# A change to a kernel

A Trainium2 kernel in Tile. Each change is traced through the code before it is run; then its result is given, and at the end why.

## The inputs

From the reference program:

~~~python
D_MODEL = 1024
BATCH = 1
SEQ = 512
DEPTH = 2
DEC_BATCH = 8
DEC_SEQ = 16
PAST_LEN = 128
CHUNK = 64
N_MIXERS = 2
N_RET_LAYERS = (DEPTH + 1) // 2
N_SGU_LAYERS = DEPTH // 2
RET_HEADS = 4
RET_DK = D_MODEL // RET_HEADS
RET_DV = 2 * RET_DK
RET_QK = RET_HEADS * RET_DK
RET_V = RET_HEADS * RET_DV
ROPE_BASE = 10000.0
SGU_CHUNK = 128
SGU_GROUPS = 4
SGU_D = 3 * D_MODEL
SGU_DG = SGU_D // SGU_GROUPS
FFN_D = 2816
CONV_W = 3
EPS = 1e-6
kernel_name = "hybrid_retention_sgu_convffn_stream_step"
_first_inputs = setup_inputs
_narrow_inputs = setup_inputs
~~~

The reference program's inputs, by name, type and shape:

~~~text
x_prompt: float32 [1, 512, 1024]
x_sample: float32 [8, 16, 1024]
state_ret: float32 [1, 8, 4, 256, 512]
state_ffn_conv: float32 [2, 8, 2, 5632]
c_prompt: float32 [1, 1024]
c_sample: float32 [8, 1024]
w_ada: float32 [2, 1024, 6144]
b_ada: float32 [2, 6144]
norm_mix_g: float32 [2, 1024]
norm_ffn_g: float32 [2, 1024]
ret_w_in: float32 [1, 1024, 6144]
ret_gn_g: float32 [1, 2048]
ret_w_out: float32 [1, 2048, 1024]
sgu_w_in: float32 [1, 1024, 6144]
sgu_ln_g: float32 [1, 3072]
sgu_ln_b: float32 [1, 3072]
sgu_w_s: float32 [1, 4, 128, 128]
sgu_b_s: float32 [1, 4, 128]
sgu_w_out: float32 [1, 3072, 1024]
ffn_w_up: float32 [2, 1024, 5632]
ffn_conv_w: float32 [2, 3, 5632]
ffn_conv_b: float32 [2, 5632]
ffn_w_down: float32 [2, 2816, 1024]
final_g: float32 [1024]
~~~

## The kernel

This version passes the check below. Parts that the changes do not touch are left out, as marked.

~~~python
from contextlib import ExitStack
import numpy as np
import concourse.bacc as bacc
import concourse.bass as bass
import concourse.tile as tile
from concourse import mybir
from concourse.bass_utils import run_bass_kernel_spmd
from concourse.masks import make_identity
F32 = mybir.dt.float32
F32R = mybir.dt.float32r
I32 = mybir.dt.int32
ACT = mybir.ActivationFunctionType
ALU = mybir.AluOpType
PSUM = bass.MemoryType.PSUM
DRAM = bass.MemoryType.DRAM
D = 1024
KD = 8
SEQ = 512
NB = 8
T = 16
NA, NBH = 384, 256
R = 640
NSEQ = 9
HEADS = 4
DK, DV = 256, 512
SGU = 3072
FFN = 2816
NF = 22
EPS = 1e-6
CH = 64
class Trunk:
    def __init__(self, ctx, tc, io):
        self.tc, self.nc, self.io, self.ctx = tc, tc.nc, io, ctx
        self.const = ctx.enter_context(tc.tile_pool(name="const", bufs=1))
        self.xp = ctx.enter_context(tc.tile_pool(name="xp", bufs=1))
        self.wp = ctx.enter_context(tc.tile_pool(name="wp", bufs=4))
        self.hp = ctx.enter_context(tc.tile_pool(name="hp", bufs=16))
        self.tp = ctx.enter_context(tc.tile_pool(name="tp", bufs=2))
        self.ps = ctx.enter_context(tc.tile_pool(name="ps", bufs=6, space=PSUM))
        self.todo = []
        self.ahead = []
        self.acc = [None, None]
        self.rate = 1
        self.rates = []
        self.dr = ctx.enter_context(tc.tile_pool(name="dr", bufs=2, space=DRAM))
    def bank(self, name="pb"):
        return self.ps.tile([128, 512], F32, tag="b", name=name, bufs=6)
    def sbank(self, name="sb"):
        return self.ps.tile([128, 512], F32, tag="s", name=name, bufs=2)
    def mm(self, out, l, r, start, stop):
        self.last_mm = self.nc.tensor.matmul(out, l, r, start=start, stop=stop).ins
    def split_w(self, src, kt, cols, eng=None):
        n = kt * cols
        self.trickle(self.rates.pop(0) if self.rates else self.rate)
        raw = self.ahead.pop(0) if self.ahead else self.load_w(src, kt, cols)
        hi = self.wp.tile([128, 1024], F32R, tag="wh", name="wh")
        lo = self.wp.tile([128, 1024], F32R, tag="wl", name="wl")
        self.nc.scalar.copy(hi[:, :n], raw[:, :n])
        (eng or self.nc.vector).tensor_tensor(lo[:, :n], raw[:, :n], hi[:, :n].bitcast(F32), op=ALU.subtract)
        v = lambda t: t[:, :n].rearrange("p (k c) -> p k c", k=kt)
        return v(hi), v(lo)
    def load_w(self, src, kt, cols):
        n = kt * cols
        raw = self.wp.tile([128, 1024], F32, tag="wr", name="wr", bufs=3)
        self.nc.sync.dma_start(
            raw[:, :n].rearrange("p (k c) -> p k c", k=kt), src.rearrange("(k p) c -> p k c", p=128)
        )
        return raw
    def preload(self, src, kt, cols):
        self.ahead.append(self.load_w(src, kt, cols))
    def w8(self, w, c0, cols=256):
        out = []
        for kh in range(2):
            hi, lo = self.split_w(w[kh * 512:(kh + 1) * 512, c0:c0 + cols], 4, cols)
            out += [(hi[:, k], lo[:, k]) for k in range(4)]
        return out
    def rstd(self, out, v, n):
        nc, p = self.nc, self.tp
        sh = p.tile([128, n], I32, tag="rs0", name="rs0")
        nc.vector.tensor_scalar(sh, v.bitcast(I32), 1, None, op0=ALU.logical_shift_right)
        sd = p.tile([128, n], I32, tag="rs1", name="rs1")
        nc.vector.tensor_scalar(sd, sh, -1, 0x5F3759DF, op0=ALU.mult, op1=ALU.add)
        c = sd.bitcast(F32)
        for i in range(3):
            a = p.tile([128, n], F32, tag="rsa", name="rsa")
            nc.vector.tensor_tensor(a, c, c, op=ALU.mult)
            b = p.tile([128, n], F32, tag="rsb", name="rsb")
            nc.vector.scalar_tensor_tensor(b, a, -0.5, v, op0=ALU.mult, op1=ALU.mult)
            o = out if i == 2 else p.tile([128, n], F32, tag=f"rsc{i}", name="rsc")
            nc.vector.scalar_tensor_tensor(o, b, 1.5, c, op0=ALU.add, op1=ALU.mult)
            c = o
    def mm3(self, out, w, h, start, stop):
        self.mm(out, w[0], h[0], start, False)
        self.mm(out, w[0], h[1], False, False)
        self.mm(out, w[1], h[0], False, stop)
    def mm3_ws(self, pA, pB, w, h, start, stop):
        whi, wlo = w
        hAh, hAl, hBh, hBl = h
        self.mm(pA, whi, hAh, start, False)
        self.mm(pB, whi, hBh, start, False)
        self.mm(pA, whi, hAl, False, False)
        self.mm(pB, whi, hBl, False, False)
        self.mm(pA, wlo, hAh, False, stop)
        self.mm(pB, wlo, hBh, False, stop)
    def setup(self):
        nc, io, const = self.nc, self.io, self.const
        self.ident = const.tile([128, 128], F32, name="ident")
        make_identity(nc, self.ident)
        self.ones = const.tile([128, 128], F32, name="ones")
        nc.vector.memset(self.ones, 1.0)
        self.xA = [self.xp.tile([128, NA], F32, name=f"xA{d}") for d in range(KD)]
        self.xB = [self.xp.tile([128, NBH], F32, name=f"xB{d}") for d in range(KD)]
        self.mod = [const.tile([128, 48, NSEQ], F32, name=f"mod{l}") for l in range(2)]
        self.sT = const.tile([128, KD, 32], F32, name="sT")
# ... lines 115 to 128 left out
        self.vec = const.tile([128, nt * 128], F32, name="vec")
        self.vcol = {}
        with self.tc.tile_pool(name="setup", bufs=1, reuse_waits="tile") as sp:
            crow = sp.tile([32, D], F32, name="crow")
# ... lines 133 to 135 left out
            vr = [sp.tile([128, 128], F32, name=f"vr{i}") for i in range(nt)]
            if total % 128:
                nc.gpsimd.memset(vr[-1], 0.0)
            r0 = 0
            for names, src, each in rows:
# ... lines 141 to 144 left out
                while done < n:
                    t, p0 = divmod(r0 + done, 128)
                    m = min(n - done, 128 - p0)
                    nc.gpsimd.dma_start(
                        vr[t][p0:p0 + m, :],
                        src[done * 128:(done + m) * 128].rearrange("(r c) -> r c", c=128),
# ... lines 151 to 153 left out
            xr = [sp.tile([128, D], F32, name=f"xr{b}") for b in range(5)]
            def load_x(b):
                src = io["x_prompt"][0, b * 128:(b + 1) * 128, :] if b < 4 else io["x_sample"].rearrange("b t d -> (b t) d")
                nc.sync.dma_start(xr[b], src)
            def turn_x(half):
                for d in range(KD):
                    pb = self.bank()
                    b0, nb = ((0, 3), (3, 2))[half]
                    for b in range(nb):
                        nc.tensor.transpose(pb[:, b * 128:(b + 1) * 128], xr[b0 + b][:, d * 128:(d + 1) * 128], self.ident)
                    if half == 0:
                        nc.vector.tensor_copy(self.xA[d], pb[:, :NA])
                    else:
                        nc.scalar.copy(self.xB[d], pb[:, :NBH])
                    self.square(half, d, half == 0)
            for b in range(3):
                load_x(b)
            nc.scalar.activation(crow, crow, ACT.Silu)
            pb = self.sbank()
            for k in range(KD):
                nc.tensor.transpose(pb[:, k * 32:(k + 1) * 32], crow[:, k * 128:(k + 1) * 128], self.ident[:32, :32])
            nc.vector.tensor_copy(self.sT.rearrange("p k s -> p (k s)"), pb[:, :256])
            def turn_vec(i):
                pb = self.sbank()
                nc.tensor.transpose(pb[:, :128], vr[i], self.ident)
                nc.vector.tensor_copy(self.vec[:, i * 128:(i + 1) * 128], pb[:, :128])
            turn_x(0)
            w = io["ret_w_in"][0]
            ws = [[], []]
            first = []
            def lazy(dp):
                if dp == 1:
                    for i in range(2):
                        self.preload(w[0:512, i * D:i * D + 256], 4, 256)
                    load_x(3)
                    load_x(4)
                if dp == 2:
                    turn_x(1)
                    self.preload(w[512:1024, 0:256], 4, 256)
                if dp == 0:
                    turn_vec(0)
                self.ada_pair(dp, sp)
            def after(h, d0):
                if d0 % 4 == 0:
                    for i in range(2):
                        hi, lo = self.split_w(w[d0 * 128:(d0 + 4) * 128, i * D:i * D + 256], 4, 256, nc.gpsimd if d0 == 0 else None)
                        ws[i] += [(hi[:, k], lo[:, k]) for k in range(4)]
                if not first:
                    first.extend(self.bank("pA") for _ in range(4))
                for k in (d0, d0 + 1):
                    for j in range(4):
                        whi, wlo = ws[j // 2][k]
                        s = slice(j % 2 * 128, (j % 2 + 1) * 128)
                        self.mm3(first[j][:, :NA], (whi[:, s], wlo[:, s]), h[k][0:2], k == 0, k == KD - 1)
                if d0 == 4:
                    with self.tc.issue_after(self.last_mm):
                        for i in range(1, nt):
                            turn_vec(i)
            h, emit = self.norm(0, 0, lazy, after)
            emit(0)
            self.first = (ws, [first[0:2], first[2:4]])
            emit(1)
            return h
    def ada_pair(self, dp, pool):
        nc, io = self.nc, self.io
        pb = self.bank("pada")
        for part, j0 in enumerate((8 + 2 * dp, 2 * dp)):
            raw = pool.tile([128, KD, 256], F32, tag="wide", name="wide", bufs=4)
            nc.sync.dma_start(raw, io["w_ada"][0, :, j0 * 128:(j0 + 2) * 128].rearrange("(k p) c -> p k c", p=128))
            for k in range(KD):
                v = raw[:, k].rearrange("p (j c q) -> p j c q", c=4, q=32)
                for c in range(4):
                    nc.tensor.matmul(
                        pb[32 * c:32 * c + 32, part * 64:(part + 1) * 64], self.sT[:, k, :], v[:, :, c, :],
                        start=(k == 0 and part == 0), stop=(k == KD - 1 and part == 1), skip_group_check=True,
                    )
        sb = self.tp.tile([128, 128], F32, tag="t2", name="adas", bufs=3)
        nc.scalar.copy(sb, pb[:, :128])
        tr = self.tp.tile([128, 4, 32], F32, tag="t2", name="adat", bufs=3)
        nc.vector.transpose(tr.rearrange("p j s -> p (j s)"), sb)
        for part, j0 in enumerate((8 + 2 * dp, 2 * dp)):
            nc.vector.tensor_tensor(
                self.mod[0][:, j0:j0 + 2, :], tr[:, 2 * part:2 * part + 2, 0:NSEQ],
                self.col("ba0", j0, 2).unsqueeze(2).to_broadcast([128, 2, NSEQ]), op=ALU.add,
            )
    def col(self, name, i, n=1):
        c = self.vcol[name] + i
        return self.vec[:, c:c + n]
    def ada(self, l, m):
        nc, io = self.nc, self.io
        box = []
        def step(k, hf):
            if not box:
                box.append(self.bank("pada"))
            mult(box[0], load(k, hf), k, hf)
        def load(k, hf):
            raw = self.wp.tile([128, 1024], F32, tag="wr", name="wa", bufs=3)
            c0 = m * 2048 + hf * 1024
            nc.sync.dma_start(raw, io["w_ada"][l, k * 128:(k + 1) * 128, c0:c0 + 1024])
            return raw
        def mult(pb, raw, k, hf):
# ... lines 255 to 260 left out
            if k == KD - 1 and hf == 1:
                sb = self.tp.tile([128, 512], F32, tag="t2", name="adas", bufs=3)
                nc.scalar.copy(sb, pb)
                tr = self.tp.tile([128, 16, 32], F32, tag="t2", name="adat", bufs=3)
# ... lines 265 to 272 left out
    def trickle(self, n):
        for _ in range(min(n, len(self.todo))):
            self.todo.pop(0)()
    def square(self, half, d, quick=False):
        nc = self.nc
        x = (self.xA, self.xB)[half][d]
        n = (NA, NBH)[half]
        if d == 0:
            self.acc[half] = self.tp.tile([128, n], F32, tag=f"acc{half}", name="acc", bufs=1)
            nc.scalar.activation(self.acc[half], x, ACT.Square)
            return
        sq = self.hp.tile([128, n], F32, tag="h1", name="sq") if half else self.tp.tile([128, n], F32, tag="n", name="sq", bufs=4)
        nc.scalar.activation(sq[:, :n], x, ACT.Square)
        eng = nc.vector if d == KD - 1 or quick else nc.gpsimd
        eng.tensor_tensor(self.acc[half], self.acc[half], sq[:, :n], op=ALU.add)
    def norm_rstd(self, half):
        nc = self.nc
        nb = (3, 2)[half]
        acc = self.acc[half]
        pb = self.sbank("pss")
        for b in range(nb):
            self.mm(pb[:, 2 * b:2 * b + 2], acc[:, b * 128:(b + 1) * 128], self.ones[:, 0:2], True, True)
        v = self.tp.tile([128, nb], F32, tag="nv", name="nv")
        nc.vector.tensor_scalar(
            v, pb[:, 0:2 * nb].rearrange("p (b two) -> p b two", two=2)[:, :, 0], 1.0 / D, EPS, op0=ALU.mult, op1=ALU.add
        )
        rs = self.tp.tile([128, nb], F32, tag="nrs", name="nrs")
        self.rstd(rs, v, nb)
        return rs, nb
    def norm(self, l, which, lazy=None, after=None):
        nc = self.nc
        g = self.col(f"{'nm' if which == 0 else 'nf'}{l}", 0, 8)
        base = 24 * which
        mod = self.mod[l]
        res = [[None] * 4 for _ in range(KD)]
        Am = self.tp.tile([128, KD, NSEQ], F32, tag="Am", name="Am")
        def scale(d0, n):
            nc.vector.scalar_tensor_tensor(
                Am[:, d0:d0 + n], mod[:, base + 8 + d0:base + 8 + d0 + n, :], 1.0,
                g[:, d0:d0 + n].unsqueeze(2).to_broadcast([128, n, NSEQ]), op0=ALU.add, op1=ALU.mult,
            )
        if lazy is None:
            scale(0, KD)
        sh = lambda d: mod[:, base + d, :]
        early = {}
        def ready(half):
            rs, nb = self.norm_rstd(half)
            dg = self.tp.tile([128, 3, 128], F32, tag="t2", name="dg", bufs=3)
            nc.vector.tensor_tensor(
                dg[:, :nb, :],
                self.ident.unsqueeze(1).to_broadcast([128, nb, 128]),
                rs.unsqueeze(2).to_broadcast([128, nb, 128]),
                op=ALU.mult,
            )
            early[half] = dg, nb
        def spread(half):
            dg, nb = early[half]
            n = nb * 128
            pr = self.sbank("pR")
            self.mm(pr[:, :n], self.ones, dg[:, :nb, :].rearrange("p b c -> p (b c)"), True, True)
            early[half] = nb, n, pr
        def emit(half):
            if half not in early:
                ready(half)
            if len(early[half]) == 2:
                spread(half)
            nb, n, pr = early[half]
            for d in range(KD):
                if lazy is not None and half == 0 and d % 2 == 0:
                    lazy(d // 2)
                    scale(d, 2)
                    if d == 6:
                        ready(1)
                    if d:
                        after(res, d - 2)
                x = (self.xA if half == 0 else self.xB)[d]
                u = self.tp.tile([128, NA], F32, tag="n", name="nu", bufs=4)
                nc.vector.tensor_tensor(u[:, :n], pr[:, :n], x, op=ALU.mult)
                f = self.tp.tile([128, NA], F32, tag="n", name="nf", bufs=4)
                Ad, Bd = Am[:, d, 0:1], sh(d)[:, 0:1]
                on_dve = half == 0 and d in (0, 2, 5, 7)
                npm = NA if half == 0 else 128
                if on_dve:
                    nc.vector.tensor_scalar(f[:, :npm], u[:, :npm], Ad, Bd, op0=ALU.mult, op1=ALU.add)
                else:
                    nc.scalar.activation(f[:, :npm], u[:, :npm], ACT.Identity, bias=Bd, scale=Ad)
                if half == 1:
                    us = u[:, 128:256].rearrange("p (b t) -> p b t", t=T)
                    fs = f[:, 128:256].rearrange("p (b t) -> p b t", t=T)
                    bc = lambda a: a[:, 1:NSEQ].unsqueeze(2).to_broadcast([128, NB, T])
                    eng = nc.vector if d in (0, 4) else nc.gpsimd
                    eng.tensor_tensor(us, us, bc(Am[:, d]), op=ALU.mult)
                    eng.tensor_tensor(fs, us, bc(sh(d)), op=ALU.add)
                hi = self.hp.tile([128, n], F32R, tag=f"h{half}", name="hi")
                lo = self.hp.tile([128, n], F32R, tag=f"h{half}", name="lo")
                nc.scalar.copy(hi, f[:, :n])
                eng = nc.vector if half == 1 or d in (0, 5) else nc.gpsimd
                eng.tensor_tensor(lo, f[:, :n], hi.bitcast(F32), op=ALU.subtract)
                res[d][2 * half] = hi
                res[d][2 * half + 1] = lo
                if after is not None and half == 0 and d == 7:
                    spread(1)
                    after(res, 6)
        return res, emit
    def residual(self, l, gbase, d, pA, pB, final):
        self.residual_a(l, gbase, d, pA, final)
        self.residual_b(l, gbase, d, pB, final)
    def residual_a(self, l, gbase, d, pA, final=True):
        g = self.mod[l][:, gbase + d, :]
        self.nc.vector.scalar_tensor_tensor(self.xA[d], pA[:, :NA], g[:, 0:1], self.xA[d], op0=ALU.mult, op1=ALU.add)
        if final:
            self.square(0, d)
    def residual_b(self, l, gbase, d, pB, final=True):
# ... lines 386 to 390 left out
        t = self.tp.tile([128, 128], F32, tag="rest", name="rest", bufs=1)
# ... lines 392 to 400 left out
    def hrow(self, h, k, rb):
        if rb < 3:
            return h[k][0][:, rb * 128:(rb + 1) * 128], h[k][1][:, rb * 128:(rb + 1) * 128]
        return h[k][2][:, (rb - 3) * 128:(rb - 2) * 128], h[k][3][:, (rb - 3) * 128:(rb - 2) * 128]
    def proj_rows(self, h, w, rb):
        pb = self.bank("prow")
        for k in range(KD):
            hh, hl = self.hrow(h, k, rb)
            whi, wlo = w[k]
            self.mm(pb[:, :256], hh, whi, k == 0, False)
            self.mm(pb[:, :256], hh, wlo, False, False)
            self.mm(pb[:, :256], hl, whi, False, k == KD - 1)
        return pb
    def proj_cols(self, h, w, i):
        pA, pB = self.bank("pA"), self.bank("pB")
        for k in range(KD):
            whi, wlo = w[k]
            s = slice(i * 128, (i + 1) * 128)
            self.mm3_ws(pA[:, :NA], pB[:, :NBH], (whi[:, s], wlo[:, s]), h[k], k == 0, k == KD - 1)
        return pA, pB
    def proj_half(self, h, w, i, half):
        n = (NA, NBH)[half]
        pb = self.bank(("pA", "pB")[half])
        s = slice(i * 128, (i + 1) * 128)
        for k in range(KD):
            whi, wlo = w[k]
            self.mm3(pb[:, :n], (whi[:, s], wlo[:, s]), h[k][2 * half:2 * half + 2], k == 0, k == KD - 1)
        return pb
    def proj_set(self, h, ws, split):
        tiles = [(w, i) for w in ws for i in range(2)]
        if not split:
            return [self.proj_cols(h, w, i) for w, i in tiles]
        return [[self.proj_half(h, w, i, half) for w, i in tiles] for half in range(2)]
    def retention(self, l, h, mid):
        nc, io = self.nc, self.io
        with ExitStack() as ctx:
            rp = ctx.enter_context(self.tc.tile_pool(name="rp", bufs=1, reuse_waits="tile"))
            cos = rp.tile([128, R], F32, name="cos")
            sin = rp.tile([128, R], F32, name="sin")
            kdt = rp.tile([128, HEADS, 5], F32, name="kdt")
            qdt = rp.tile([128, HEADS, T], F32, name="qdt")
# ... lines 442 to 445 left out
            qd = rp.tile([128, 2, NB, 32], F32, name="qd")
# ... lines 447 to 464 left out
    def ret_first(self, h):
        out = []
        ws, pa = self.first
        for p in pa:
            r = [self.rp.tile([128, R], F32, tag="qk", name="qk", bufs=4) for _ in range(2)]
            self.rotate(r, p, 0)
            out.append(r)
        for w, r in zip(ws, out):
            self.rotate(r, [self.proj_half(h, w, i, 1) for i in range(2)], 1)
        return out
    def ret_qk(self, h, base, hd):
        w = self.w8(self.io["ret_w_in"][0], base + hd * DK)
        p1 = self.proj_cols(h, w, 0)
        p2 = self.proj_cols(h, w, 1)
        r = [self.rp.tile([128, R], F32, tag="qk", name="qk", bufs=4) for _ in range(2)]
        for hf in range(2):
            self.rotate(r, (p1[hf], p2[hf]), hf)
        return r
    def rotate(self, r, p, hf):
        nc = self.nc
        c0, n = ((0, NA), (NA, NBH))[hf]
        a, b = p[0][:, :n], p[1][:, :n]
        cs, sn = self.cos[:, c0:c0 + n], self.sin[:, c0:c0 + n]
        for dst, x, y, op in ((r[0], cs, sn, ALU.subtract), (r[1], sn, cs, ALU.add)):
            t0 = self.tp.tile([128, NA], F32, tag="n", name="rt", bufs=4)[:, :n]
            t1 = self.tp.tile([128, NA], F32, tag="n", name="rt", bufs=4)[:, :n]
            nc.vector.tensor_tensor(t0, a, x, op=ALU.mult)
            nc.vector.tensor_tensor(t1, b, y, op=ALU.mult)
            nc.gpsimd.tensor_tensor(dst[:, c0:c0 + n], t0, t1, op=op)
    def ret_v(self, h, hd, between):
        nc, rp = self.nc, self.rp
        big = rp.tile([128, 10 * DV], F32R, tag="vy", name="v", bufs=1)
# ... lines 497 to 508 left out
    def ret_probs(self, hd, dtab, pb, n, c0):
        nc, rp = self.nc, self.rp
        pr = self.tp.tile([128, SEQ], F32, tag="t2", name="pr", bufs=3)
        ph = self.tp.tile([128, SEQ], F32R, tag="t2", name="ph", bufs=3)
        pl = self.tp.tile([128, SEQ], F32R, tag="t2", name="pl", bufs=3)
        nc.vector.tensor_tensor(pr[:, :n], pb[:, :n], dtab[:, c0:c0 + n], op=ALU.mult)
        nc.scalar.copy(ph[:, :n], pr[:, :n])
        nc.vector.tensor_tensor(pl[:, :n], pr[:, :n], ph[:, :n].bitcast(F32), op=ALU.subtract)
        return ph, pl
    def ret_keys(self, hd, k, dt, sk):
        nc, rp = self.nc, self.rp
        khi = rp.tile([128, 5, 128], F32R, tag="kd", name="khi", bufs=2)
        klo = rp.tile([128, 5, 128], F32R, tag="kd", name="klo", bufs=2)
        for half, nb in ((4, 1), (0, 4)):
# ... lines 523 to 537 left out
    def ret_prep(self, hd, qk):
        nc, io, rp = self.nc, self.io, self.rp
        q, k = qk
        dtab = rp.tile([128, R], F32, tag="dtab", name="dtab", bufs=1)
# ... lines 542 to 551 left out
        sk = self.dr.tile([2, NB, 3, T, 128], F32, tag="sk", name="sk")
        return dtab, probs, sk, self.ret_keys(hd, k, 0, sk)
    def ret_inner(self, hd, qk, v, prep):
# ... lines 555 to 558 left out
        o = [rp.tile([128, DV], F32, tag="o", name="o", bufs=5) for _ in range(5)]
        sv = self.dr.tile([NB, 3, T, DV], F32, tag="sv", name="sv")
# ... lines 561 to 566 left out
        for dt in range(2):
# ... lines 568 to 574 left out
            so = self.tp.tile([128, DV], F32, tag="t2", name="so", bufs=3)
# ... lines 576 to 580 left out
        for rnd in range(4):
# ... lines 582 to 586 left out
            for pair in range(2):
                t = rp.tile([128, 2, DV], F32, tag="s0", name="s0", bufs=3)
                nc.sync.dma_start(t, part(io["state_ret"], pair))
                s0.append(t)
            def read_state(i):
                return nc.tensor.matmul(
                    pos[32 * i:32 * i + 32, :], self.qd[:, dt, 2 * i + par, :], s0[i // 2][:, i % 2], start=False,
                    stop=True, skip_group_check=True,
                ).ins
# ... lines 596 to 615 left out
            if dt == 0:
                stt = rp.tile([112, 2, DK + DV], F32R, tag="st", name="st", bufs=1)
# ... lines 618 to 623 left out
            for sq in range(2):
                pbs = [self.sbank("psn") for _ in range(2)]
                self.mm(pbs[1], st[1][:, sq, dt * 128:(dt + 1) * 128], st[1][:, sq, DK:], True, True)
                for ins in free:
                    self.tc.add_manual_dep(
# ... lines 629 to 645 left out
    def group_norm(self, o, r0, nr):
        nc, rp = self.nc, self.rp
        mv = rp.tile([128, 3, 2], F32, tag="mv", name="mv", bufs=2)
        for i in range(nr):
            st6 = rp.tile([128, 6], F32, tag="st6", name="st6", bufs=2)
            nc.vector.bn_stats(st6, o[r0 + i])
            nc.vector.bn_aggr(mv[:, i], st6)
        vv = rp.tile([128, nr], F32, tag="gv", name="gv", bufs=2)
        nc.vector.tensor_scalar(vv, mv[:, :nr, 1], EPS, None, op0=ALU.add)
        rs = rp.tile([128, nr], F32, tag="grs", name="grs", bufs=2)
# ... lines 656 to 660 left out
    def ret_gate(self, h, hd, o, last):
# ... lines 662 to 667 left out
        for n, (e, rb) in enumerate(order):
# ... lines 669 to 671 left out
            if n < 3:
                if n == 0:
                    more = self.tp.tile([128, 2 * NF * 18], F32, tag="cs", name="sgs", bufs=1)
                sg = more[:, n * 256:(n + 1) * 256]
            elif n < 5:
                sg = self.tp.tile([128, (NA, NBH)[n - 3]], F32, tag=f"acc{n - 3}", name="sga", bufs=1)[:, :256]
            else:
                sg = rp.tile([128, 256], F32, tag="sg", name="sg", bufs=3)
# ... lines 680 to 683 left out
    def ret_turn(self, hd, o):
        nc, rp = self.nc, self.rp
        big = rp.tile([128, 8, R], F32R, tag="vy", name="yT", bufs=1)
        yT = [[None] * 4 for _ in range(4)]
        def turn(hf):
            b0, nb = ((0, 3), (3, 2))[hf]
            n = nb * 128
            c0 = b0 * 128
            for ft in range(4):
                gn = self.col("gn", hd * 4 + ft)
                pt = self.sbank("pyT")
                for b in range(nb):
                    nc.tensor.transpose(pt[:, b * 128:(b + 1) * 128], o[b0 + b][:, ft * 128:(ft + 1) * 128], self.ident)
                yh, yl = big[:, 2 * ft, c0:c0 + n], big[:, 2 * ft + 1, c0:c0 + n]
                nc.scalar.activation(yh, pt[:, :n], ACT.Copy, scale=gn)
                nc.vector.scalar_tensor_tensor(
                    yl, pt[:, :n], gn, yh.bitcast(F32), op0=ALU.mult, op1=ALU.subtract
                )
                yT[ft][2 * hf:2 * hf + 2] = [yh, yl]
        return yT, turn
    def ret_out(self, l, hd, yT, turn, mid):
        w_out = self.io["ret_w_out"][0]
        wp = lambda dp: self.split_w(w_out[hd * DV:(hd + 1) * DV, dp * 256:(dp + 1) * 256], 4, 256)
        if mid is None:
            for dp in range(4):
                whi, wlo = wp(dp)
                for i in range(2):
                    pA, pB = self.bank("pxA"), self.bank("pxB")
                    s = slice(i * 128, (i + 1) * 128)
                    for ft in range(4):
                        self.mm3_ws(pA[:, :NA], pB[:, :NBH], (whi[:, ft, s], wlo[:, ft, s]), yT[ft], ft == 0, ft == 3)
                    self.residual(l, 16, 2 * dp + i, pA, pB, False)
            return
        ws = [wp(dp) for dp in range(4)]
        for hf, fin in ((0, self.residual_a), (1, self.residual_b)):
            n = (NA, NBH)[hf]
            for d in range(KD):
                whi, wlo = ws[d // 2]
                s = slice(d % 2 * 128, (d % 2 + 1) * 128)
                pb = self.bank(("pxA", "pxB")[hf])
                for ft in range(4):
                    self.mm3(pb[:, :n], (whi[:, ft, s], wlo[:, ft, s]), yT[ft][2 * hf:2 * hf + 2], ft == 0, ft == 3)
                fin(l, 16, d, pb)
            if hf == 0:
                turn(1)
                mid()
    def down(self, l, gbase, w, tiles, mid):
        nk = len(tiles)
        def parts(kk, halves):
            out = []
            for hf in halves:
                c0, n = ((0, NA), (NA, NBH))[hf]
                hi = self.hp.tile([128, n], F32R, tag=f"h{hf}", name="ghi")
                lo = self.hp.tile([128, n], F32R, tag=f"h{hf}", name="glo")
                src = tiles[kk][:, c0:c0 + n]
                self.nc.scalar.copy(hi, src)
                self.nc.vector.tensor_tensor(lo, src, hi.bitcast(F32), op=ALU.subtract)
                out += [hi, lo]
            return out
        for d0, nd in ((0, 2), (2, 3), (5, 3)):
            acc = [(self.bank("dA"), self.bank("dB")) for _ in range(nd)]
            kt = 4 if nd == 2 else 2
            blocks = [(k0, min(kt, nk - k0)) for k0 in range(0, nk, kt)]
            tail = blocks[-4:] if d0 == 5 else []
            for k0, kn in blocks[:len(blocks) - len(tail)]:
                whi, wlo = self.split_w(w[k0 * 128:(k0 + kn) * 128, d0 * 128:(d0 + nd) * 128], kn, nd * 128)
                ops = [parts(k0 + i, (0, 1)) for i in range(kn)]
                last = k0 + kn == nk
                order = [(i, d) for i in range(kn) for d in range(nd)]
                if last:
                    order = [(i, d) for d in range(nd) for i in range(kn)]
                for i, d in order:
                    s = slice(d * 128, (d + 1) * 128)
                    pA, pB = acc[d]
                    self.mm3_ws(
                        pA[:, :NA], pB[:, :NBH], (whi[:, i, s], wlo[:, i, s]), ops[i], k0 + i == 0, k0 + i == nk - 1
                    )
                    if k0 + i == nk - 1:
                        self.residual(l, gbase, d0 + d, pA, pB, True)
            if not tail:
                continue
            held = []
            for k0, kn in tail:
                whi, wlo = self.split_w(w[k0 * 128:(k0 + kn) * 128, d0 * 128:(d0 + nd) * 128], kn, nd * 128)
                for i in range(kn):
                    held.append((k0 + i, whi[:, i], wlo[:, i], parts(k0 + i, (0, 1))))
            for hf, fin in ((0, self.residual_a), (1, self.residual_b)):
                n = (NA, NBH)[hf]
                head, end = held[:-2], held[-2:]
                order = [(x, d) for x in head for d in range(nd)] + [(x, d) for d in range(nd) for x in end]
                for (kk, whi, wlo, p), d in order:
                    s = slice(d * 128, (d + 1) * 128)
                    self.mm3(acc[d][hf][:, :n], (whi[:, s], wlo[:, s]), p[2 * hf:2 * hf + 2], False, kk == nk - 1)
                    if kk == nk - 1:
                        fin(l, gbase, d0 + d, acc[d][hf])
                if hf == 0:
                    mid()
    def conv_buf(self, f, pool, stT):
        nc = self.nc
        b = pool.tile([128, 2 + SEQ + NB * (T + 2)], F32, tag="up", name="up", bufs=4)
        bs = b[:, 2 + SEQ:].rearrange("p (b t) -> p b t", t=T + 2)
        nc.gpsimd.memset(b[:, 0:2], 0.0)
        nc.gpsimd.tensor_copy(bs[:, :, 0:2], stT[:, f, :].rearrange("p (b t) -> p b t", t=2))
        return b
    def conv_a(self, l, f, pA, b, c):
        nc = self.nc
        nc.scalar.copy(b[:, 2:2 + NA], pA[:, :NA])
        nc.scalar.activation(c[:, :NA], pA[:, :NA], ACT.Identity, bias=self.col(f"cb{l}", f), scale=self.col(f"cw{l}2", f))
    def conv_b(self, l, f, pB, b, c, cs):
        nc = self.nc
        bs = b[:, 2 + SEQ:].rearrange("p (b t) -> p b t", t=T + 2)
        nc.scalar.copy(b[:, 2 + NA:2 + SEQ], pB[:, :128])
        nc.scalar.copy(bs[:, :, 2:], pB[:, 128:256].rearrange("p (b t) -> p b t", t=T))
        nc.scalar.activation(c[:, NA:], pB[:, :NBH], ACT.Identity, bias=self.col(f"cb{l}", f), scale=self.col(f"cw{l}2", f))
        cp, cq = c[:, :SEQ], c[:, SEQ:].rearrange("p (b t) -> p b t", t=T)
        for j in (1, 0):
            wj = self.col(f"cw{l}{j}", f)
            nc.vector.scalar_tensor_tensor(cp, b[:, j:j + SEQ], wj, cp, op0=ALU.mult, op1=ALU.add)
            nc.vector.scalar_tensor_tensor(cq, bs[:, :, j:j + T], wj, cq, op0=ALU.mult, op1=ALU.add)
        nc.gpsimd.tensor_copy(cs[0][:, f, :].rearrange("p (b t) -> p b t", t=2), bs[:, :, T:T + 2])
        nc.gpsimd.tensor_copy(cs[1][:, f, :], b[:, SEQ:SEQ + 2])
    def ffn(self, l, h, emit, mid):
        nc, io = self.nc, self.io
        w_up, w_down = io["ffn_w_up"][l], io["ffn_w_down"][l]
        emit(1)
        w_head = [self.w8(w_up, 0), self.w8(w_up, FFN)]
        head = [self.bank("pA") for _ in range(4)]
        for k in range(KD):
            for j in range(4):
# ... lines 813 to 815 left out
        with self.tc.tile_pool(name="fp", bufs=1, reuse_waits="tile") as fp:
            stT = fp.tile([128, 2 * NF, 16], F32, name="stT")
            cs = self.tp.tile([128, 2 * NF * 18], F32, tag="cs", name="cs", bufs=1)
            cs = (cs[:, :704].rearrange("p (f c) -> p f c", c=16), cs[:, 704:].rearrange("p (f c) -> p f c", c=2))
            src = io["state_ffn_conv"][l].rearrange("b t (f p) -> f (b t) p", p=128)
            sr = fp.tile([128, 6, 128], F32, name="sr")
# ... lines 822 to 831 left out
            for c in range(NF // 2):
                fs = [2 * c, 2 * c + 1, NF + 2 * c, NF + 2 * c + 1]
                dst = [fp.tile([128, R], F32, tag="g", name="g", bufs=NF) for _ in range(2)]
                g += dst
                dst = dst + [fp.tile([128, R], F32, tag="cv", name="cv", bufs=2) for _ in range(2)]
                def done(j):
                    if j < 2:
                        nc.scalar.activation(dst[j], dst[j], ACT.Silu)
                    else:
                        nc.gpsimd.tensor_tensor(dst[j - 2], dst[j - 2], dst[j], op=ALU.mult)
# ... lines 842 to 861 left out
    def conv_out(self, l):
# ... lines 863 to 866 left out
        for s, f0, nf in [(0, i, min(8, 2 * NF - i)) for i in range(0, 2 * NF, 8)] + [(1, 0, 2 * NF)]:
# ... lines 868 to 871 left out
            co = self.tp.tile([128, 128], F32, tag="t2", name="co", bufs=3)
            nc.vector.tensor_copy(co[:n], pb[:n, :128])
            nc.sync.dma_start(dst[s][f0:f0 + nf], co[:n])
    def sgu(self, l, h, emit, mid):
        nc, io = self.nc, self.io
        w_in, w_out = io["sgu_w_in"][0], io["sgu_w_out"][0]
        GR = 4
# ... lines 879 to 881 left out
        for i in range(2):
            for k in range(KD):
                for rb in range(3):
                    hh, hl = self.hrow(h, k, rb)
                    whi, wlo = w_head[i][k]
                    for n, (a, b) in enumerate(((hh, whi), (hh, wlo), (hl, whi))):
                        nc.tensor.matmul(
                            head[rb][:, i * 256:(i + 1) * 256], a, b, start=(k == i == n == 0),
                            stop=(k == KD - 1 and i == 1 and n == 2), skip_group_check=True,
                        )
        with self.tc.tile_pool(name="gp", bufs=1, reuse_waits="tile") as gp:
            wr = self.tp.tile([128, GR, 128], F32, tag="t2", name="wsr", bufs=3)
            nc.sync.dma_start(wr, io["sgu_w_s"][0].rearrange("g p s -> p g s"))
            nc.gpsimd.memset(wr[0:CH, :, CH:], 0.0)
            wT = gp.tile([128, GR, 256], F32, name="wT")
            nc.gpsimd.memset(wT[:, :, 128:], 0.0)
            pb = self.sbank("pws")
            for g in range(GR):
# ... lines 900 to 905 left out
            BS = gp.tile([128, GR, 128], F32, name="BS")
            nc.sync.dma_start(BS, io["sgu_b_s"][0].partition_broadcast(128))
            NC = SGU // 256
            stats = self.tp.tile([128, 2 * NF * 18], F32, tag="cs", name="stats", bufs=1)
            stats = stats[:, :5 * 2 * NC * 6].rearrange("p (r c s) -> p r c s", r=5, s=6)
            v = []
            for c in range(0, NC, 2):
                vt = [[gp.tile([128, 5, 128], F32, tag="vy", name="vt", bufs=2 * NC + 1) for _ in range(2)] for _ in range(2)]
# ... lines 914 to 917 left out
                for i, rb in order:
                    if c and rb == 0:
                        w = self.w8(w_in, SGU + (c + i) * 256)
                    if c == 0 and rb < 3:
                        pb = head[rb][:, i * 256:(i + 1) * 256]
                    else:
                        pb = self.proj_rows(h, ws[i] if c == 0 else w, rb)
                    for j in range(2):
                        nc.scalar.activation(vt[i][j][:, rb, :], pb[:, j * 128:(j + 1) * 128], ACT.Gelu_apprx_tanh)
                        nc.vector.bn_stats(stats[:, rb, 2 * (c + i) + j, :], vt[i][j][:, rb, :])
                v += vt
            mv = gp.tile([128, 5, 2], F32, name="mvs")
            for rb in range(5):
                nc.vector.bn_aggr(mv[:, rb], stats[:, rb].rearrange("p c s -> p (c s)"))
            vv = gp.tile([128, 5], F32, name="vvs")
            nc.vector.tensor_scalar(vv, mv[:, :, 1], EPS, None, op0=ALU.add)
            rs = gp.tile([128, 5], F32, name="rss")
            self.rstd(rs, vv, 5)
            shift = gp.tile([128, 1], F32, name="shift")
            nc.vector.scalar_tensor_tensor(shift, mv[:, 4, 0:1], -1.0, rs[:, 4:5], op0=ALU.mult, op1=ALU.mult)
            ys = []
            box = {}
            def scaled(g):
                wg = self.tp.tile([128, 4, 128], F32, tag="t2", name="wg", bufs=3)
                nc.vector.tensor_tensor(
                    wg, wT[:, g, 0:128].unsqueeze(1).to_broadcast([128, 4, 128]),
                    rs[:, 0:4].unsqueeze(2).to_broadcast([128, 4, 128]), op=ALU.mult,
                )
                ws = gp.tile([128, 128], F32, tag="ws", name="ws", bufs=2)
                nc.vector.tensor_tensor(ws, wT[:, g, 128:256], rs[:, 4:5].to_broadcast([128, 128]), op=ALU.mult)
                box[g] = [wg[:, i] for i in range(4)] + [ws]
            def tables(g):
                wg = box[g]
                MW = gp.tile([128, R + 256], F32, tag="MW", name="MW", bufs=1)
                pm = [self.sbank("pm") for _ in range(2)]
                for rb in range(5):
                    self.mm(
                        pm[rb // 3][:, rb % 3 * 128:(rb % 3 + 1) * 128], mv[:, rb, 0:1].to_broadcast([128, 128]),
                        wg[rb], True, True,
                    )
                self.mm(pm[1][:, 256:], self.ones, wT[:, g, :], True, True)
                nc.scalar.copy(MW[:, :NA], pm[0][:, :NA])
                nc.scalar.copy(MW[:, NA:], pm[1])
                box["t"] = wg, MW[:, :R], MW[:, R:]
            def product(ft):
                c, i = divmod(ft, 2)
                if i == 0:
                    self.w_u = self.w8(w_in, c * 256)
                pA, pB = self.proj_cols(h, self.w_u, i)
                u = gp.tile([128, R], F32, tag="vy", name="u", bufs=2 * NC + 1)
                nc.scalar.activation(u[:, :NA], pA[:, :NA], ACT.Gelu_apprx_tanh)
                nc.scalar.activation(u[:, NA:], pB[:, :NBH], ACT.Gelu_apprx_tanh)
                return u
            def rows_out(ft):
                cs = slice(ft * 128, (ft + 1) * 128)
                vs = gp.tile([128, 128], F32, tag="vs", name="vs", bufs=2)
                t2 = gp.tile([128, 2, 128], F32, tag="lgb", name="lgb", bufs=1)
                lgb, lbb = t2[:, 0], t2[:, 1]
                nc.sync.dma_start(lgb, io["sgu_ln_g"][0, cs].partition_broadcast(128))
                nc.sync.dma_start(lbb, io["sgu_ln_b"][0, cs].partition_broadcast(128))
                nc.scalar.activation(vs, v[ft // 2][ft % 2][:, 4, :], ACT.Identity, bias=shift, scale=rs[:, 4:5])
                nc.gpsimd.tensor_tensor(vs, vs, lgb, op=ALU.mult)
                nc.gpsimd.tensor_tensor(vs, vs, lbb, op=ALU.add)
                nc.sync.dma_start(io["sgu_v"].rearrange("n b t c -> (n b t) c")[:, cs], vs)
            def mix(ft, u):
                g = ft // 6
                wg, M, W1 = box["t"]
                vt = v[ft // 2][ft % 2]
                lg, lb = self.col("lg", ft), self.col("lb", ft)
                bs = BS[:, g, :]
                e1 = gp.tile([128, 256], F32, tag="e1", name="e1", bufs=1)
                nc.gpsimd.tensor_scalar(e1, W1, lb, None, op0=ALU.mult)
                nc.gpsimd.tensor_tensor(e1[:, :128], e1[:, :128], bs, op=ALU.add)
                es = e1[:, 128:256].rearrange("p (b t) -> p b t", t=T)
                nc.gpsimd.tensor_tensor(es, es, bs[:, 0:T].unsqueeze(1).to_broadcast([128, NB, T]), op=ALU.add)
                mA, mB = self.sbank("mA"), self.sbank("mB")
                for rb in range(5):
                    dst = mA[:, rb * 128:(rb + 1) * 128] if rb < 3 else mB[:, (rb - 3) * 128:(rb - 2) * 128]
                    self.mm(dst, vt[:, rb, :], wg[rb], True, True)
                ma = self.tp.tile([128, NA], F32, tag="n", name="ma", bufs=4)
                mb = self.tp.tile([128, NA], F32, tag="n", name="mb", bufs=4)
                nc.vector.tensor_tensor(ma, mA[:, :NA], M[:, :NA], op=ALU.subtract)
                nc.vector.tensor_tensor(mb[:, :NBH], mB[:, :NBH], M[:, NA:], op=ALU.subtract)
                m3 = ma.rearrange("p (b c) -> p b c", c=128)
                nc.vector.scalar_tensor_tensor(
                    m3, m3, lg, e1[:, :128].unsqueeze(1).to_broadcast([128, 3, 128]), op0=ALU.mult, op1=ALU.add
                )
                nc.vector.tensor_tensor(u[:, :NA], u[:, :NA], ma, op=ALU.mult)
                nc.vector.scalar_tensor_tensor(mb[:, :NBH], mb[:, :NBH], lg, e1, op0=ALU.mult, op1=ALU.add)
                nc.vector.tensor_tensor(u[:, NA:], u[:, NA:], mb[:, :NBH], op=ALU.mult)
                rows_out(ft)
                ys.append(u)
            scaled(0)
            tables(0)
            pend = None
            for ft in range(2 * NC):
                cur = product(ft)
                if pend is not None:
                    mix(ft - 1, pend)
                    if ft % 6 == 2 and ft < 18:
                        scaled(ft // 6 + 1)
                    if ft % 6 == 0:
                        tables(ft // 6)
                pend = cur
            mix(2 * NC - 1, pend)
            self.down(l, 16, w_out, ys, mid)
    def final(self, half):
        nc, io = self.nc, self.io
        nb = (3, 2)[half]
        rs = self.norm_rstd(half)[0]
        xs = []
        for d in range(KD):
            t = self.hp.tile([128, nb * 128], F32, tag=f"h{half}", name="xs")
            nc.scalar.activation(t, (self.xA if half == 0 else self.xB)[d], ACT.Copy, scale=self.col("fg", d))
            xs.append(t)
        for q in range(2):
            for b in range(nb):
# ... lines 1035 to 1037 left out
                if half and b:
                    yo = self.wp.tile([128, 1024], F32, tag="wr", name="yo", bufs=3)[:, :512]
                else:
                    yo = self.tp.tile([128, 512], F32, tag="t2", name="yo", bufs=3)
# ... lines 1042 to 1054 left out
        def follow(l, which):
            def mid():
                if l == 2:
                    self.final(0)
                    return
                nxt[:] = self.norm(l, which)
                nxt[1](0)
            return mid
# ... lines 1063 to 1068 left out
def _tables():
    f = np.float32
    half = DK // 2
    inv = np.power(f(10000.0), -np.arange(half, dtype=f) / f(half)).astype(f)
    pos = np.concatenate([np.arange(SEQ, dtype=f), np.tile(f(128) + np.arange(T, dtype=f), NB)])
# ... lines 1074 to 1096 left out
_OUT = [
# ... lines 1098 to 1101 left out
def kernel(**inputs):
    nc = bacc.Bacc("TRN2", target_bir_lowering=False, num_devices=1)
    arrays, io = {}, {}
    for name, a in list(inputs.items()) + list(_tables().items()):
        a = np.ascontiguousarray(a)
        arrays[f"in_{name}"] = a
        io[name] = nc.dram_tensor(f"in_{name}", a.shape, mybir.dt.from_np(a.dtype), kind="ExternalInput").ap()
    for name, shape in _OUT:
        io[name] = nc.dram_tensor(f"out_{name}", shape, F32, kind="ExternalOutput").ap()
# ... lines 1111 to 1116 left out
~~~

## The check

Each version is built for the chip and then run in the instruction-level simulator with its race detector on. The run must end, and the outputs must be finite and agree with the reference within bounds. A version can fail by a data race, a semaphore race, a deadlock, NaN or inf, wrong values, a read of memory that it has not written, or a refusal by the build. The simulator fills memory that was never written with NaN and refuses most reads of bytes that still belong to an earlier tile. Tile gives a tile its slot at its first write; tiles of one tag take their slots in the order in which the code first writes them, while other ready work may be reordered; a deadlock over slots is found when the kernel is built.

## Change 1, to the kernel above

~~~diff
--- before.py
+++ after.py
@@ -56,7 +56,9 @@
         hi = self.wp.tile([128, 1024], F32R, tag="wh", name="wh")
         lo = self.wp.tile([128, 1024], F32R, tag="wl", name="wl")
         self.nc.scalar.copy(hi[:, :n], raw[:, :n])
-        (eng or self.nc.vector).tensor_tensor(lo[:, :n], raw[:, :n], hi[:, :n].bitcast(F32), op=ALU.subtract)
+        self.last_split = (eng or self.nc.vector).tensor_tensor(
+            lo[:, :n], raw[:, :n], hi[:, :n].bitcast(F32), op=ALU.subtract
+        ).ins
         v = lambda t: t[:, :n].rearrange("p (k c) -> p k c", k=kt)
         return v(hi), v(lo)
     def load_w(self, src, kt, cols):
@@ -177,6 +179,7 @@
                 pb = self.sbank()
                 nc.tensor.transpose(pb[:, :128], vr[i], self.ident)
                 nc.vector.tensor_copy(self.vec[:, i * 128:(i + 1) * 128], pb[:, :128])
+            turn_vec(0)
             turn_x(0)
             w = io["ret_w_in"][0]
             ws = [[], []]
@@ -190,13 +193,17 @@
                 if dp == 2:
                     turn_x(1)
                     self.preload(w[512:1024, 0:256], 4, 256)
-                if dp == 0:
-                    turn_vec(0)
                 self.ada_pair(dp, sp)
             def after(h, d0):
                 if d0 % 4 == 0:
                     for i in range(2):
-                        hi, lo = self.split_w(w[d0 * 128:(d0 + 4) * 128, i * D:i * D + 256], 4, 256, nc.gpsimd if d0 == 0 else None)
+                        hi, lo = self.split_w(w[d0 * 128:(d0 + 4) * 128, i * D:i * D + 256], 4, 256, nc.gpsimd if d0 == 0 and i else None)
+                        if d0 == 0:
+                            dep = mybir.DependencyClass.Sync if i else mybir.DependencyClass.NoSync
+                            self.tc.add_manual_dep(
+                                self.last_split, self.last_dg.name,
+                                mybir.DependencyInfo(dep, mybir.DependencyReason.DATA), reason="rstd first",
+                            )
                         ws[i] += [(hi[:, k], lo[:, k]) for k in range(4)]
                 if not first:
                     first.extend(self.bank("pA") for _ in range(4))
@@ -318,12 +325,12 @@
         def ready(half):
             rs, nb = self.norm_rstd(half)
             dg = self.tp.tile([128, 3, 128], F32, tag="t2", name="dg", bufs=3)
-            nc.vector.tensor_tensor(
+            self.last_dg = nc.vector.tensor_tensor(
                 dg[:, :nb, :],
                 self.ident.unsqueeze(1).to_broadcast([128, nb, 128]),
                 rs.unsqueeze(2).to_broadcast([128, nb, 128]),
                 op=ALU.mult,
-            )
+            ).ins
             early[half] = dg, nb
         def spread(half):
             dg, nb = early[half]
@@ -740,6 +747,7 @@
                 self.nc.vector.tensor_tensor(lo, src, hi.bitcast(F32), op=ALU.subtract)
                 out += [hi, lo]
             return out
+        squares = []
         for d0, nd in ((0, 2), (2, 3), (5, 3)):
             acc = [(self.bank("dA"), self.bank("dB")) for _ in range(nd)]
             kt = 4 if nd == 2 else 2
@@ -759,7 +767,12 @@
                         pA[:, :NA], pB[:, :NBH], (whi[:, i, s], wlo[:, i, s]), ops[i], k0 + i == 0, k0 + i == nk - 1
                     )
                     if k0 + i == nk - 1:
-                        self.residual(l, gbase, d0 + d, pA, pB, True)
+                        self.residual(l, gbase, d0 + d, pA, pB, False)
+                        squares += [(0, d0 + d), (1, d0 + d)]
+                if not last and squares:
+                    for half, d in squares:
+                        self.square(half, d)
+                    squares = []
             if not tail:
                 continue
             held = []
@@ -966,7 +979,7 @@
                 pA, pB = self.proj_cols(h, self.w_u, i)
                 u = gp.tile([128, R], F32, tag="vy", name="u", bufs=2 * NC + 1)
                 nc.scalar.activation(u[:, :NA], pA[:, :NA], ACT.Gelu_apprx_tanh)
-                nc.scalar.activation(u[:, NA:], pB[:, :NBH], ACT.Gelu_apprx_tanh)
+                self.u_act = nc.scalar.activation(u[:, NA:], pB[:, :NBH], ACT.Gelu_apprx_tanh).ins
                 return u
             def rows_out(ft):
                 cs = slice(ft * 128, (ft + 1) * 128)
@@ -975,7 +988,8 @@
                 lgb, lbb = t2[:, 0], t2[:, 1]
                 nc.sync.dma_start(lgb, io["sgu_ln_g"][0, cs].partition_broadcast(128))
                 nc.sync.dma_start(lbb, io["sgu_ln_b"][0, cs].partition_broadcast(128))
-                nc.scalar.activation(vs, v[ft // 2][ft % 2][:, 4, :], ACT.Identity, bias=shift, scale=rs[:, 4:5])
+                with self.tc.issue_after(self.u_act):
+                    nc.scalar.activation(vs, v[ft // 2][ft % 2][:, 4, :], ACT.Identity, bias=shift, scale=rs[:, 4:5])
                 nc.gpsimd.tensor_tensor(vs, vs, lgb, op=ALU.mult)
                 nc.gpsimd.tensor_tensor(vs, vs, lbb, op=ALU.add)
                 nc.sync.dma_start(io["sgu_v"].rearrange("n b t c -> (n b t) c")[:, cs], vs)
~~~

### Trace

1. Hunks in order.
   - `split_w` stores the `lo` subtract as `self.last_split`; tags `wh`, `wl`, `wr` are unchanged.
   - `turn_vec(0)` moves ahead of `turn_x(0)`; it touches PSUM tag `s` and `self.vec[:, 0:128]`.
   - `lazy` loses that call.
   - `after`: at `d0 == 0` the i=0 split moves from GpSimd to VectorE, and both splits get a manual edge to `self.last_dg`.
   - `ready` stores the `dg` multiply as `self.last_dg`.
   - `down`: residuals of groups (0,2) and (2,3) run with `final=False`; `squares` holds (half, d) pairs and issues them after the next non-last block. Tags `acc0`, `acc1`, `n`, `h1`.
   - `product` stores the second GELU as `self.u_act`.
   - `rows_out` wraps the `vs` activation in `issue_after(self.u_act)`. Tags `vy` (25 slots) and `vs` (2).

2. `turn_vec(0)`. It reads `vr[0]`, loaded by `nc.gpsimd.dma_start(vr[t][p0:p0 + m, :], ...)` (the rest of the fill is partly left out), and `self.ident`, built at the top of `setup`. Both writers are traced before the new place. The readers of `self.vec` come later: the `ba0` add in `ada_pair` is reached inside `lazy(0)`, and `scale(d, 2)` follows it. Moving the writer earlier keeps it before every printed reader. Bank tag `s` has 2 slots, and the PSUM tile is released by the `tensor_copy`. No wait is lost.

3. Is `self.last_dg` bound before `after` reads it? `emit(0)` calls `ready(0)` first because `half not in early`. At d=0 there is no `after`; at d=2 `after(res, 0)` runs, so `last_dg` is the multiply of half 0. `ready(1)` rebinds it only at d=6, after the `d0 == 0` use. Bound, and to the intended instruction.

4. Do those two edges close a circle? The arguments are the dependent instruction and the name of the one it depends on; the reason "rstd first" fits that: the split follows `dg`. `dg` needs `rs`, which needs `acc[0]` and `xA`, all written in `turn_x(0)`. None of them needs a `wl` tile or the split. The i=0 edge joins two VectorE instructions, so `NoSync` only orders the queue, and no data passes along it. The i=1 edge crosses from VectorE to GpSimd and uses `Sync`. The operands of the i=0 subtract are SBUF tiles starting at partition 0, legal on VectorE. The data waits on `raw` and `hi` remain tile dependencies. No circle here.

5. `down`, with nk=22 (`ffn`) or 24 (`sgu`).
   - Group (0,2), kt=4: for nk=22 the blocks start at 0,4,...,20. `squares` is empty until block 20, which is `last`; it becomes (0,0),(1,0),(0,1),(1,1). `not last` is false, so nothing is issued yet.
   - Group (2,3), kt=2: block 0 is not last, so the four squares are issued; d=0 allocates `acc` before d=1 adds to it. Its last block collects d=2,3,4.
   - Group (5,3): tail is 4 blocks, leaving 7 (nk=22) or 8 (nk=24). Block 0 issues d=2,3,4. The tail handles d=5,6,7 through `residual_a`/`residual_b` with `final=True`.
   So `acc[0]` holds all eight before `mid()` reads it, in order 0 to 7, and the pending list ends empty. How `residual_b` uses `final` is left out in part; `ret_out` already passes False there.

6. Can the deferred squares starve a tag? `sq` for half 1 takes an `h1` slot out of 16. At the flush point the block's `parts` took 4 `h1` tiles, released by matmuls that do not need `sq`. `sq` needs only `xB`, whose residual precedes it, and is freed by the `acc` add. The tail later holds 8 x 2 = 16 `h1` tiles, but the flush is traced before the tail, so those squares take their slots first. Half 0 uses `n`, 4 slots, freed likewise. No block found in this hunk.

7. The `vy` tag in `sgu`. `NC = SGU // 256` = 12, so `bufs=2 * NC + 1` = 25. The `vt` loop runs c = 0,2,4,6,8,10, with 2 x 2 tiles each: 24 slots. Every `vt` is read later in `mix(ft)` as `vt = v[ft // 2][ft % 2]`, and `u` shares the tag. So 1 slot is free when the product loop starts.

8. Loop by hand.
   - ft=0: `product(0)` writes u0 into slot 25. `pend` is None, so `mix` does not run. u0 stays live, since `ys` carries it to `down`.
   - ft=1: `product(1)` allocates u1, the 26th tile. Its first write is `nc.scalar.activation(u[:, :NA], pA[:, :NA], ...)`, which needs a released slot. `self.u_act` becomes the second activation of u1. Then `mix(0, u0)` runs.
   Which tile can be released for u1? v[0][0] is read by the `mix(0)` matmuls and by the `vs` activation of `rows_out(0)`, `v[ft // 2][ft % 2][:, 4, :]`. The other 23 `vt` tiles wait on `mix(1)` to `mix(23)`, traced later still. u0 is live.

9. Before the change this was solvable: the `vs` activation of `rows_out(0)` is traced after u1's activations, but it is ready work on ScalarE that may be issued ahead of them. It reads v[0][0], `shift` and `rs`, all complete, and writes a `vs` tile with a free slot.

10. Does the new edge take that freedom away? `with self.tc.issue_after(self.u_act):` adds an ordering edge from each instruction traced on that instruction's engine. Both are ScalarE activations, so the edge applies. At `rows_out(0)`, `self.u_act` is the activation of u1, not u0, because `cur = product(ft)` precedes `mix(ft - 1, pend)`. The chain is:
   - u1's first write needs the slot of v[0][0];
   - v[0][0] is released only after the `vs(0)` activation has read it;
   - `vs(0)` must be issued after u1's second activation;
   - that activation writes the tile u1, which has no slot yet.
   The Trainium skill states that the ScalarE queue is strict FIFO, so issuing `vs(0)` later on the same queue cannot unblock an instruction ahead of it.

11. Could another release break the circle? First writes in one tag keep code order, so u2 cannot take over. `mix(1)` runs at ft=2 and its `vs(1)` is tied to u2's activation, which itself comes after u1. v[0][1] therefore cannot be released either, and no 26th slot exists. The circle holds on every schedule.

12. Forecast. Hunks 1 to 6 order their new accesses by tile dependencies, and every new name is bound before use. The `rows_out` hunk ties the last reader of v[0][0] behind the write that needs that tile's slot. It is certain, independent of timing, and met while the build assigns slots, before any simulated access. The version should fail as a slot deadlock at build.

Verdict before the run: it deadlocks (chance of passing: 4 in 100).

### Result

The version deadlocked.

~~~text
DeadlockException: Deadlock detected!
Tile lgb_15253 (needed by I-15254, InstDMACopy from kernel.py::989) is waiting for a slot of tag 'lgb' (without tag= or offset=, a tile's tag is its name) of pool 'gp' (bufs=1); all of that tag's slots are held by lgb_15161.
Tile ws_15793 (needed by I-15794, InstTensorTensor from kernel.py::960) is waiting for a slot of tag 'ws' (without tag= or offset=, a tile's tag is its name) of pool 'gp' (bufs=2); all of that tag's slots are held by ws_15010, ws_15262.
Tile wg_16322 (needed by I-16323, InstTensorTensor from kernel.py::955) is waiting for a slot of tag 't2' of pool 'tp' (bufs=3); all of that tag's slots are held by wg_15008, wg_15260, wg_15791.
Tile u_15138 (needed by I-15139, InstActivation from kernel.py::981) is waiting for a slot of tag 'vy' of pool 'gp' (bufs=25); all of that tag's slots are held by u_15085, vt_13242, vt_13243, vt_13244, vt_13245, vt_13386, vt_13387, vt_13388, vt_13389, vt_13704, vt_13705, vt_13706, vt_13707, vt_14022, vt_14023, vt_14024, vt_14025, vt_14340, vt_14341, vt_14342, vt_14343, vt_14658, vt_14659, vt_14660, vt_14661.
Tile ghi_17142 (needed by I-17144, InstTensorCopy from kernel.py::746) is waiting for a slot of tag 'h0' of pool 'hp' (bufs=16); all of that tag's slots are held by hi_12781, hi_12789, hi_12797, hi_12805, hi_12813, hi_12821, hi_12829, hi_12837, lo_12782, lo_12790, lo_12798, lo_12806, lo_12814, lo_12822, lo_12830, lo_12838.
Tile ghi_17146 (needed by I-17148, InstTensorCopy from kernel.py::746) is waiting for a slot of tag 'h1' of pool 'hp' (bufs=16); all of that tag's slots are held by hi_12972, hi_12982, hi_12992, hi_13002, hi_13012, hi_13022, hi_13032, hi_13042, lo_12973, lo_12983, lo_12993, lo_13003, lo_13013, lo_13023, lo_13033, lo_13043.
[cut]
~~~

## Trying a fix

Steps 8 to 11 found this fault. `u_15138`, the second product's tile, needs a `vy` slot; `u_15085` (first product) and 24 `vt` tiles hold all 25. The `vs` activation, also holding up `lgb_15161`, waits for that write through `self.u_act`. It must follow its own product instead.

~~~diff
--- before.py
+++ after.py
@@ -980,5 +980,5 @@
                 u = gp.tile([128, R], F32, tag="vy", name="u", bufs=2 * NC + 1)
                 nc.scalar.activation(u[:, :NA], pA[:, :NA], ACT.Gelu_apprx_tanh)
-                self.u_act = nc.scalar.activation(u[:, NA:], pB[:, :NBH], ACT.Gelu_apprx_tanh).ins
+                box["u", ft] = nc.scalar.activation(u[:, NA:], pB[:, :NBH], ACT.Gelu_apprx_tanh).ins
                 return u
             def rows_out(ft):
@@ -989,5 +989,5 @@
                 nc.sync.dma_start(lgb, io["sgu_ln_g"][0, cs].partition_broadcast(128))
                 nc.sync.dma_start(lbb, io["sgu_ln_b"][0, cs].partition_broadcast(128))
-                with self.tc.issue_after(self.u_act):
+                with self.tc.issue_after(box["u", ft]):
                     nc.scalar.activation(vs, v[ft // 2][ft % 2][:, 4, :], ACT.Identity, bias=shift, scale=rs[:, 4:5])
                 nc.gpsimd.tensor_tensor(vs, vs, lgb, op=ALU.mult)
~~~

`rows_out(0)` now follows u0, which already has the 25th slot, so v[0][0] can be released to u1. In general u(ft) needs `vs(ft - 1)`, which follows only u(ft - 1), and the chain runs backwards to u0. The `vs` activations stay ordered behind a GELU, and no tile or slot is added. The remaining risk is a fault hidden later, chiefly in the deferred squares of `down`; steps 5 and 6 found none, and that weighs little. Chance of passing: 88 in 100.

The patched version passed the check.

The run confirms that waiting on `box["u", ft]` removes the deadlock and that no fault behind it fails the check; the patched version was not run on a chip. The patch cures the fault. It gives up the part of the ordering that could not be met: `vs` of `ft` must now be issued ahead of the GELUs of `product(ft + 1)`, because they write the tile that takes the slot it helps to free. The moved `turn_vec(0)`, the split edges and the deferred squares passed together, so none is proven alone.

## Why change 1 failed

An instruction that must run before a slot is freed must not be ordered behind a write of the tile that waits for that slot. The rule follows from the slot count in the code and from the message. That `issue_after` adds such an edge is its documented behaviour. Before the change nothing tied the `vs` activation to a later `u`, so ScalarE could be given it first and the `vt` tile could be released.

On a chip. The build stops while the instructions are being ordered, so no program exists and nothing reaches a chip.

The trace in hindsight. The forecast was right. Steps 7, 8, 10 and 11 decided it and hold: the slots are full after one `u`, and `self.u_act` is one trip ahead.

Step 9 holds too: the starting version passes, and with all 25 slots held the second `u` can be written only after a `vs` activation has let a `vt` tile go.

Step 4's reading of the `add_manual_dep` arguments rested on the reason text. The patched version keeps both edges, the moved `turn_vec(0)` and the deferred squares, and passes, so no doubt of steps 2 to 6 is left as far as the check goes. The pass alone does not show which way the two edges point. Step 5's account of `residual_b` rested partly on left-out lines.

To carry over. When an ordering edge is taken from an attribute that a software-pipelined loop overwrites, work out which trip's instruction it holds at the point of use, and check that this instruction's tile does not need the slot that the ordered instruction frees.
